# Batched matrix product with a shared weight, then rotary embedding per head

A Trainium2 kernel in Tile, and a series of changes to it. Each change is traced through the code, then its result is given.

The kernel treats the output as 16 groups of four 128-row tiles, casts `x` and `weight` to fp16, transposes each tile on the PE (row tiles) or on DVE (block pairs), and multiplies it by six weight chunks into PSUM. DVE multiplies each PSUM unit by the cosine and signed sine tables in `csn`; Pool, or PE or DVE in the last group, adds the two products with the halves swapped into `ov`, from which SP and ACT store. Row tiles arrive in ten `xs` slots, block pairs in three `xb` slots (SP) or `xh` slots (Pool), and, after the first four row tiles, `pump` issues the SP loads of `x` as casts are emitted; `pool_loads` issues the Pool ones. `Flow.do` orders everything: it records, per string key, the semaphore totals of the last writer and the readers, and `settle` drops a wait that another wait already implies. Each DMA slot has a named semaphore that rises by 16 per DMA.

## The reference

~~~python
import numpy as np
def setup_inputs():
    batch, seq, hidden, n_heads = (16, 512, 768, 12)
    head_dim = hidden // n_heads
    return {'x': np.random.randn(batch, seq, hidden).astype(np.float32), 'weight': np.random.randn(hidden, hidden).astype(np.float32), 'cos': np.random.randn(seq, head_dim).astype(np.float32), 'sin': np.random.randn(seq, head_dim).astype(np.float32), 'n_heads': n_heads}
def reference(x: np.ndarray, weight: np.ndarray, cos: np.ndarray, sin: np.ndarray, n_heads: int) -> np.ndarray:
    batch, seq, hidden = x.shape
    head_dim = hidden // n_heads
    y = np.matmul(x, weight)
    y = y.reshape(batch, seq, n_heads, head_dim)
    y1, y2 = (y[..., :head_dim // 2].copy(), y[..., head_dim // 2:].copy())
    cos_exp = cos[np.newaxis, :, np.newaxis, :].copy()
    sin_exp = sin[np.newaxis, :, np.newaxis, :].copy()
    cos1, cos2 = (cos_exp[..., :head_dim // 2].copy(), cos_exp[..., head_dim // 2:].copy())
    sin1, sin2 = (sin_exp[..., :head_dim // 2].copy(), sin_exp[..., head_dim // 2:].copy())
    out1 = y1 * cos1 - y2 * sin1
    out2 = y2 * cos2 + y1 * sin2
    out = np.concatenate([out1, out2], axis=-1)
    return out.reshape(batch, seq, hidden).astype(np.float32)
import numpy as _np_drawn
_drawn = setup_inputs
def setup_inputs():
    _np_drawn.random.seed(54217700)
    return _drawn()
~~~

## The kernel

This version passes the check below.

~~~python
from contextlib import ExitStack
import numpy as np
import concourse.bass as bass
import concourse.tile as tile
from concourse import mybir
from concourse.bass import ds, ts
from concourse._compat import with_exitstack
FP32 = mybir.dt.float32
FP16 = mybir.dt.float16
MULT = mybir.AluOpType.mult
ADD = mybir.AluOpType.add
class Flow:
    def __init__(self, nc, tc):
        self.nc, self.tc = nc, tc
        self.eng = {
            "pe": nc.tensor, "dve": nc.vector, "act": nc.scalar,
            "pool": nc.gpsimd, "sp": nc.sync,
        }
        self.sems, self.count, self.known, self.order = {}, {}, {}, {}
        self.wrote, self.readby = {}, {}
        self.seen = {e: {} for e in self.eng}
    def sem(self, name):
        if name not in self.sems:
            self.sems[name] = self.tc.alloc_semaphore("f_" + name)
            self.count[name] = 0
        return self.sems[name]
    def do(self, e, make, reads=(), writes=(), dma=None, tick=True, after=0):
        need = {}
        for k in reads:
            for s, v in self.wrote.get(k, {}).items():
                need[s] = max(need.get(s, 0), v)
        for k in writes:
            for d in (self.wrote, self.readby):
                for s, v in d.get(k, {}).items():
                    need[s] = max(need.get(s, 0), v)
        if e == "pe":
            need.pop("pe", None)
            if after:
                need["pe"] = after
        waits = self.settle(e, need)
        for s, v in waits[:-1]:
            self.eng[e].wait_ge(self.sem(s), v)
        i = make(self.eng[e])
        if waits:
            s, v = waits[-1]
            i.wait_op(self.sem(s), v, "sem-ge")
        name, step = (dma, 16) if dma else (e, 1)
        self.sem(name)
        self.order[name] = len(self.order) + sum(self.count.values())
        at = self.count[name] + step
        if tick or dma:
            i.then_inc(self.sems[name], step)
            self.count[name] = at
            self.known[name, at] = dict(self.seen[e])
        for k in reads:
            d = self.readby.setdefault(k, {})
            d[name] = max(d.get(name, 0), at)
        for k in writes:
            self.wrote[k] = {name: at}
            self.readby[k] = {}
        return i
    def settle(self, e, need):
        seen = self.seen[e]
        left = [(s, v) for s, v in need.items() if seen.get(s, 0) < v]
        out = []
        for s, v in left:
            if any(
                (t, u) != (s, v) and self.known.get((t, u), {}).get(s, 0) >= v
                for t, u in left
            ):
                continue
            out.append((s, v))
        for s, v in left:
            seen[s] = max(seen.get(s, 0), v)
            for t, u in self.known.get((s, v), {}).items():
                seen[t] = max(seen.get(t, 0), u)
        return out
    def finish(self, e, keys):
        need = {}
        for k in keys:
            for d in (self.wrote, self.readby):
                for s, v in d.get(k, {}).items():
                    need[s] = max(need.get(s, 0), v)
        need = {s: v for s, v in need.items() if s not in self.eng}
        old = sorted(self.settle(e, need), key=lambda q: -self.order[q[0]])
        for s, v in old[:1] + old[1::2] + old[2::2][::-1]:
            self.eng[e].wait_ge(self.sem(s), v)
@with_exitstack
def kernel_body(
    ctx: ExitStack,
    tc: tile.TileContext,
    x: bass.AP,
    weight: bass.AP,
    cos: bass.AP,
    sin: bass.AP,
    n_heads: int,
    out: bass.AP,
):
    ctx.enter_context(tc.tile_critical(no_gpsimd_drain=True))
    nc = tc.nc
    f = Flow(nc, tc)
    do = f.do
    P = nc.NUM_PARTITIONS
    B, S, H = x.shape
    NH = int(n_heads)
    D = H // NH
    HD = D // 2
    R = 32
    NQ = P // R
    NT = H // (2 * P)
    SB = S // P
    QB = 4
    NG = B * SB // QB
    NTILE = QB * NG
    CHUNKS = [(t, e) for t in range(NT) for e in range(2)]
    LAST = NG - 1
    BLOCKS = {}
    for g in range(5, 14):
        BLOCKS[g, 1] = "pool" if g % 2 == 0 else "sp"
    BLOCKS[LAST, 1] = "sp"
    EARLY = ((2, 1), (3, 1), (4, 1))
    for p in EARLY:
        BLOCKS[p] = "sp"
    def sbuf(name, shape, dt):
        return nc.alloc_sbuf_tensor(name, shape, dt).ap()
    NX, NB, NBH, NC, NCP, NXT, NXP, NOV = 10, 3, 3, 5, 2, 8, 4, 4
    ident = sbuf("ident", [P, P], FP16)
    cold = sbuf("cold", [P, 512], FP16)
    sin_sb = sbuf("sin_sb", [P, SB, D], FP32)
    csn = sbuf("csn", [P, 2, SB, D], FP32)
    w_raw = sbuf("w_raw", [P, NT, 2, H], FP32)
    w_sb = sbuf("w_sb", [P, NT, 2, H], FP16)
    xs_b = [sbuf(f"xs{i}", [P, H], FP32) for i in range(NX)]
    xb_b = [sbuf(f"xb{i}", [P, 2 * H], FP32) for i in range(NB)]
    xh_b = [sbuf(f"xh{i}", [P, 2 * H], FP16) for i in range(NBH)]
    xc_b = [sbuf(f"xc{i}", [P, H], FP16) for i in range(NC)]
    xd_b = [sbuf(f"xd{i}", [P, 2 * H], FP16) for i in range(NCP)]
    xt_b = [sbuf(f"xt{i}", [P, NT, 2, P], FP16) for i in range(NXT)]
    xp_b = [sbuf(f"xp{i}", [P, 2 * H], FP16) for i in range(NXP)]
    tq_mem = sbuf("tq", [P, 6144], FP32)
    w_flat = w_raw.rearrange("p t e n -> p (t e n)")
    W_HOME = [f"wr{t}{h}" for t, h in CHUNKS]
    def products(at, n, lo, hi):
        mem, base, name = (tq_mem, at, "tq") if at < 6144 else (w_flat, at - 6144, "tw")
        keys = {f"{name}{c // 256}" for j in range(2)
                for c in range(base + j * n + lo, base + j * n + hi, 256)}
        v = mem[:, base : base + 2 * n].rearrange("p (j n) -> p j n", j=2)
        return v[:, :, lo:hi], sorted(keys)
    ident32 = sbuf("ident32", [P, P], FP32)
    HOMES0, HOMES, HOMESL = (0, 1024, 3072, 4096), (6144, 0, 3072), (0, 1024, 2048, 3072, 4096, 5120)
    ov_b = [sbuf(f"ov{i}", [P, QB * H], FP32) for i in range(NOV)]
    py = nc.alloc_psum_tensor("py", [P, 6 * 512], FP32).ap()
    pt2 = nc.alloc_psum_tensor("pt", [P, 2, 512], FP32).ap()
    pt_b = [pt2[:, i] for i in range(2)]
    HP = P // 2
    def ring(name, n, state={}):
        k = state.get((id(f), name), 0)
        state[id(f), name] = k + 1
        return k % n
    def copy(e, o, i_):
        return lambda eng: (
            eng.copy(out=o, in_=i_) if e == "act" else eng.tensor_copy(out=o, in_=i_)
        )
    def where(i):
        g, s = divmod(i, QB)
        return QB * (g // SB) + s, g % SB
    def pair_of(i):
        return i // QB, (i % QB) // 2
    def is_block(i):
        return pair_of(i) in BLOCKS
    xs, xc, xT = {}, {}, {}
    def load(i, e="sp"):
        b, r = where(i)
        k = ring("xs", NX)
        xs[i] = k
        do(e, lambda eng: eng.dma_start(
            out=xs_b[k], in_=x[b].rearrange("(p r) h -> r p h", r=SB)[r]),
            writes=[f"xs{k}"], dma=f"xs{k}")
    def load_quarter(gh, q):
        g, h = gh
        b, r = where(g * QB + 2 * h)
        e = BLOCKS[gh]
        src = x[b : b + 2].rearrange("b (j a r) (q k) -> r q a (b j) k", r=SB, a=R, q=NQ)
        if q == 0:
            xs[gh] = ring("xh", NBH) if e == "pool" else ring("xb", NB)
        k = xs[gh]
        name = f"xh{k}" if e == "pool" else f"xb{k}"
        buf = xh_b[k] if e == "pool" else xb_b[k]
        dst = buf.rearrange("p (j k) -> p j k", j=2 * NQ)
        do(e, lambda eng: eng.dma_start(out=dst[ts(q, R)], in_=src[r, q]),
           writes=[f"{name}q{q}"], dma=name)
    wv = weight.rearrange("(p t e) n -> t e p n", t=NT, e=2)
    def load_w(c, e="sp"):
        t, h = c
        do(e, lambda eng: eng.dma_start(out=w_raw[:, t, h], in_=wv[t, h]),
           writes=[f"wr{t}{h}"], dma=f"ov{t}_{1536 * (1 - h)}")
    def cast_w(c, e):
        t, h = c
        do(e, copy(e, w_sb[:, t, h], w_raw[:, t, h]),
           reads=[f"wr{t}{h}"], writes=[f"w{t}{h}"])
    def cast(i, e):
        k = xs[i]
        c = ring("xc", NC)
        xc[i] = c
        do(e, copy(e, xc_b[c].rearrange("p (t m e) -> p t m e", t=NT, e=2),
                   xs_b[k].rearrange("p (m t e) -> p t m e", t=NT, e=2)),
           reads=[f"xs{k}"], writes=[f"xc{c}"])
    def turn(i, e):
        c = xc[i]
        k = ring("pt", 2)
        z = ring("xt", NXT)
        src = xc_b[c].rearrange("p (t m e) -> p t e m", t=NT, e=2)
        pt = pt_b[k].bitcast(FP16)[:, 0:H].rearrange("p (t e m) -> p t e m", t=NT, e=2)
        for t, h in CHUNKS:
            do("pe", lambda eng: eng.transpose(pt[:, t, h, :], src[:, t, h, :], ident),
               reads=[f"xc{c}", "ident"], writes=[f"pt{k}"], tick=(t, h) == CHUNKS[-1])
        do(e, copy(e, xt_b[z], pt), reads=[f"pt{k}"], writes=[f"xt{z}"])
        xT[i] = (lambda t, h: xt_b[z][:, t, h, :], f"xt{z}")
    def turn_rows(i, e):
        c = xc[i]
        z = ring("xt", NXT)
        src = xc_b[c].rearrange("p (t m e) -> p t e m", t=NT, e=2)
        pts = [pt_b[r].bitcast(FP16)[:, 0 : H // 2].rearrange(
            "p (t e m) -> p t e m", t=NT, e=2) for r in range(2)]
        for t, h in CHUNKS:
            for r in range(2):
                rows = ts(r, HP)
                do("pe", lambda eng: eng.transpose(
                    pts[r][:, t, h, :], src[rows, t, h, :], ident[rows, rows]),
                    reads=[f"xc{c}", "ident"], writes=[f"pt{r}"], tick=(t, h) == CHUNKS[-1])
        do(e, copy(e, xt_b[z].rearrange("p t e (r m) -> p r (t e) m", r=2),
                   pt2.bitcast(FP16)[:, :, 0 : H // 2].rearrange("p r (c m) -> p r c m", m=HP)),
           reads=["pt0", "pt1"], writes=[f"xt{z}"])
        xT[i] = (lambda t, h: xt_b[z][:, t, h, :], f"xt{z}")
    def cast_pair(gh, e="act"):
        k = xs[gh]
        c = ring("xd", NCP)
        xc[gh] = c
        do(e, copy(e, xd_b[c].rearrange("p (t j e) -> p t j e", t=NT, e=2),
                   xb_b[k].rearrange("p (j t e) -> p t j e", t=NT, e=2)),
           reads=[f"xb{k}q{q}" for q in range(NQ)], writes=[f"xd{c}"])
    def turn_pair(gh):
        g, h = gh
        z = ring("xp", NXP)
        dst = xp_b[z].bitcast(FP32)
        if BLOCKS[gh] == "pool":
            k = xs[gh]
            src = xh_b[k].bitcast(FP32).rearrange("p (j t) -> p t j", t=NT)
            rd = [f"xh{k}q{q}" for q in range(NQ)]
        else:
            c = xc[gh]
            src, rd = xd_b[c].bitcast(FP32), [f"xd{c}"]
        v = xp_b[z].rearrange("p (t m e) -> p t e m", t=NT, e=2)
        do("dve", lambda eng: eng.transpose(out=dst, in_=src), reads=rd, writes=[f"xp{z}"])
        for s in (0, 1):
            xT[g * QB + 2 * h + s] = (
                lambda t, e, s=s: v[:, t, e, ts(s, P)], f"xp{z}")
    def units(g):
        if g < LAST:
            at = [0, 512, 1536, 2048, 3072] if g < LAST - 3 else range(0, 3073, 512)
            if g == LAST - 3:
                at = [0, 512, 1536, 2048, 2560, 3072]
            return [(c, z, py[:, c:z], [f"ps{b}" for b in range(c // 512, z // 512)], "pool")
                    for c, z in zip(at, at[1:])]
        u = [(0, 512, py[:, 0:512], ["ps0"], "pool")]
        for e in ("hold", "pool") * 3 + ("pool", "pe", "pool", "dve", "dve"):
            b, c = len(u) % 8, u[-1][1]
            w = 128 if e == "dve" else 256
            home = pt_b[b - 6] if 6 <= b else py[:, ts(b, 512)]
            u.append((c, c + w, home[:, 0:w], [f"pt{b - 6}" if 6 <= b else f"ps{b}"], e))
        return u
    def pieces(g, s):
        out_, lo = [], s * H
        for c0, c1, ps, banks, _ in units(g):
            step = 512 if len(banks) > 1 else c1 - c0
            for k, b in enumerate(banks):
                a, z = max(lo, c0 + k * step), min(lo + H, c0 + (k + 1) * step)
                if a < z:
                    out_.append((a, z, ps[:, a - c0 : z - c0], b))
        return out_
    def mm_piece(i, piece, c, start, stop, tick):
        g, s = divmod(i, QB)
        a, z, ps, bank = piece
        get, key = xT[i]
        t, h = c
        do("pe", lambda eng: eng.matmul(
            ps, get(t, h), w_sb[:, t, h, a - s * H : z - s * H], start=start, stop=stop),
            reads=[key, f"w{t}{h}"], writes=[bank], tick=tick)
    LAG = 1024
    closed = {}
    def walk(pair, r):
        g, h = divmod(pair, 2)
        for bank in ((0, 1, 2) if r == 0 else (2, 0, 1)):
            opens = (r == 0) == (bank < 2)
            lo = h * 1536 + bank * 512
            parts = [(lo, lo + 512)] if bank != 1 else [(lo, lo + 256), (lo + 256, lo + 512)]
            for a, z in parts:
                i = g * QB + a // H
                for c in CHUNKS:
                    yield z - a, (g, i, a, z, r, c, opens,
                                  opens and (a, c) == (lo, CHUNKS[0]),
                                  c == CHUNKS[-1], z == lo + 512)
    def one(g, i, a, z, r, c, opens, start, ends, whole):
        s, rows, (t, h), bank = i % QB, ts(r, HP), c, a // 512
        get, key = xT[i]
        after = closed[g, bank] if not opens and c == CHUNKS[0] else 0
        do("pe", lambda eng: eng.matmul(
            py[:, a:z], get(t, h)[rows], w_sb[rows, t, h, a - s * H : z - s * H],
            start=start, stop=not opens and ends and whole, skip_group_check=True),
            reads=[key, f"w{t}{h}"], writes=[f"ps{bank}"], tick=ends, after=after)
        if ends and whole and opens:
            closed[g, bank] = f.count["pe"]
        if ends and whole and not opens:
            ready.setdefault(g, set()).add(bank)
    ready, roped = {}, set()
    lines = [[], []]
    at = [0, LAG]
    def both(upto):
        while True:
            n = [(at[r], r) for r in (0, 1) if lines[r]]
            if not n or min(n)[0] >= upto:
                return
            r = min(n)[1]
            cols, what = lines[r].pop(0)
            at[r] += cols
            one(*what)
            g = what[0]
            for u in units(g):
                k = g, u[0]
                if k not in roped and {b for b in range(u[0] // 512, u[1] // 512)} <= ready.get(g, set()):
                    roped.add(k)
                    rope(g, u)
    ov_of = {}
    late, after_all, tq_of, held = [], [], [0], []
    def rope(g, u):
        c0, c1, ps, banks, adder = u
        w, r = c1 - c0, g % SB
        nh = w // D
        whole = 0 < g and (g, c0 // 1536) < (LAST - 4, 1)
        if adder == "dve":
            home = xs_b[0][:, 0:512].rearrange("p (j n) -> p j n", j=2)
            tq, keys = home[:, :, c0 % 256 : c0 % 256 + w], ["xs0"]
        elif 0 < g < LAST:
            lo = c0 % 1536
            if lo == 0:
                tq_of[0] = HOMES[ring("tq", len(HOMES))]
            tq, keys = products(tq_of[0], 1536, lo, lo + w)
            if tq_of[0] >= 6144:
                keys = keys + W_HOME
        elif held:
            tq, keys = products(held[0], 512, 256, 512)
        else:
            homes = HOMESL if g else HOMES0
            home = homes[ring(f"tq{g}", len(homes))]
            if adder == "hold":
                held.append(home)
            tq, keys = products(home, 512, 0, 256) if adder == "hold" else products(home, w, 0, w)
        do("dve", lambda eng: eng.tensor_tensor(
            out=tq.rearrange("p j (h d) -> p j h d", d=D),
            in0=ps.rearrange("p (h d) -> p h d", d=D)
            .unsqueeze(1).broadcast_to((P, 2, nh, D)),
            in1=csn[:, :, r, :].unsqueeze(2).broadcast_to((P, 2, nh, D)),
            op=MULT), reads=banks + ["csn"], writes=keys)
        if g not in ov_of:
            ov_of[g] = ring("ov", NOV)
        o = ov_of[g]
        if whole:
            if c0 % 1536 == 0:
                return
            c0, w = c0 - 512, 1536
            tq, keys = products(tq_of[0], 1536, 0, 1536)
        if adder == "hold":
            return
        if adder == "dve":
            if c0 % 256 == 0:
                return
            c0, w, tq = c0 - 128, 256, home
        if held:
            c0, w = c0 - 256, 512
            tq, keys = products(held.pop(), 512, 0, 512)
        def add():
            do(adder, lambda eng: eng.tensor_tensor(
                out=ov_b[o][:, ds(c0, w)].rearrange("p (h t d) -> p h t d", t=2, d=HD),
                in0=tq[:, 0].rearrange("p (h t d) -> p h t d", t=2, d=HD),
                in1=tq[:, 1].rearrange("p (h t d) -> p h t d", t=2, d=HD)[:, :, ::-1, :],
                op=ADD), reads=[q for q in keys if q not in W_HOME], writes=[f"ov{o}c{c}" for c in range(c0, c1, 64)])
        def add_pe():
            halves = tq[:, 0], tq[:, 1].rearrange("p (h t d) -> p h t d", t=2, d=HD)[:, :, ::-1, :]
            ps = py[:, 2048 : 2048 + w]
            for j in range(2):
                do("pe", lambda eng: eng.matmul(ps, ident32, halves[j], start=j == 0, stop=j == 1),
                   reads=keys + ["ident32"], writes=["ps4"], tick=j == 1)
            do("act", copy("act", ov_b[o][:, ds(c0, w)], ps), reads=["ps4"],
               writes=[f"ov{o}c{c}" for c in range(c0, c1, 64)])
        if adder == "pe":
            after_all.append(add_pe)
        elif adder == "dve":
            late.append(add)
        else:
            add()
    def store(g, c0, c1, e):
        o = ov_of[g]
        b, r = where(g * QB)
        s0, s1 = c0 // H, -(-c1 // H)
        dst = out.rearrange("b (p r) h -> r p b h", r=SB)[r, :, b + s0 : b + s1]
        src = ov_b[o].rearrange("p (b h) -> p b h", b=QB)[:, s0:s1]
        if (c1 - c0) % H:
            dst = dst[:, 0, c0 - s0 * H : c1 - s0 * H]
            src = src[:, 0, c0 - s0 * H : c1 - s0 * H]
        do(e, lambda eng: eng.dma_start(out=dst, in_=src),
           reads=[f"ov{o}c{c}" for c in range(c0, c1, 64)],
           dma=f"xs{c0 // 256 % NX}" if (c1 - c0) % H else f"ov{o}_{c0}")
    do("dve", lambda eng: eng.memset(cold, 0.0), writes=["cold"])
    do("pool", lambda eng: eng.memset(ident, 0.0), writes=["ident"])
    do("pool", lambda eng: eng.affine_select(
        out=ident, in_=ident, compare_op=mybir.AluOpType.not_equal, fill=1.0,
        base=0, pattern=[[-1, P]], channel_multiplier=1), writes=["ident"])
    do("pool", lambda eng: eng.tensor_copy(out=ident32, in_=ident),
       reads=["ident"], writes=["ident32"])
    order = [0, 1, "w0", 2, "w1", "w2", 3, "w3", "w4", "w5"]
    for k in order:
        if isinstance(k, int):
            load(k)
        else:
            load_w(CHUNKS[int(k[1])])
    do("sp", lambda eng: eng.dma_start(
        out=csn[:, 0], in_=cos.rearrange("(p r) d -> p r d", r=SB)), writes=["cos"], dma="ov3_0")
    do("sp", lambda eng: eng.dma_start(
        out=sin_sb, in_=sin.rearrange("(p r) d -> p r d", r=SB)), writes=["sin"], dma="ov3_1536")
    fetch, quarters = [], []
    soon = [p for p in sorted(BLOCKS) if BLOCKS[p] == "sp" and p not in EARLY]
    for i in range(QB, NTILE):
        if soon and i >= max(max(EARLY)[0] + 1, soon[0][0] - 1) * QB:
            quarters += [(soon[0], q) for q in (0, 2, 1, 3)]
            soon.pop(0)
        if not is_block(i):
            fetch.append(i)
            for _ in range(2 if i == QB * (LAST - 1) else 1):
                if quarters:
                    fetch.append(quarters.pop(0))
        elif pair_of(i) in EARLY:
            fetch += [(pair_of(i), q) for q in ((0, 2), (1, 3))[i % 2]]
        elif quarters and quarters[0][0] == pair_of(i):
            fetch.append(quarters.pop(0))
    fetched = [0]
    xs_used, xb_used = [0], [0]
    xs_sent, xb_sent = [4], [0]
    def pump():
        while fetched[0] < len(fetch):
            j = fetch[fetched[0]]
            if isinstance(j, int):
                if xs_sent[0] - xs_used[0] >= NX:
                    return
                load(j)
                xs_sent[0] += 1
            else:
                if j[1] == 0:
                    if xb_sent[0] - xb_used[0] >= NB:
                        return
                    xb_sent[0] += 1
                load_quarter(*j)
            fetched[0] += 1
    WARM = 12
    warmed = [0]
    def warm(k):
        for _ in range(k):
            b = warmed[0] % 6
            do("pe", lambda eng: eng.matmul(
                py[:, ts(b, 512)], cold[:, 0:P], cold, start=True, stop=warmed[0] < WARM - 6),
                reads=["cold"], writes=[f"ps{b}"], tick=False)
            warmed[0] += 1
    def mm0(i, c):
        last = c == CHUNKS[-1]
        ps = pieces(0, i)
        for p in ps:
            a, z, _, bank = p
            stop = last and (z % 512 == 0)
            mm_piece(i, p, c, False, stop, tick=last or p is ps[-1])
    def castx(i, e):
        cast(i, e)
        xs_used[0] += 1
    U0 = units(0)
    warm(9)
    castx(0, "act")
    turn(0, "dve")
    castx(1, "act")
    warm(3)
    turn(1, "dve")
    castx(2, "act")
    cast_w(CHUNKS[0], "dve")
    for i in (0, 1):
        mm0(i, CHUNKS[0])
    turn(2, "act")
    castx(3, "act")
    for c in CHUNKS[1:3]:
        cast_w(c, "dve")
        for i in (0, 1):
            mm0(i, c)
    for c in CHUNKS[:2]:
        mm0(2, c)
    turn(3, "act")
    mm0(2, CHUNKS[2])
    for c in CHUNKS[3:5]:
        cast_w(c, "dve")
        for i in (0, 1, 2):
            mm0(i, c)
    cast_w(CHUNKS[5], "dve")
    do("dve", lambda eng: eng.tensor_copy(
        out=csn[:, 1, :, 0:HD], in_=sin_sb[:, :, HD:D]), reads=["sin"], writes=["csn1"])
    do("dve", lambda eng: eng.tensor_scalar_mul(
        out=csn[:, 1, :, HD:D], in0=sin_sb[:, :, 0:HD], scalar1=-1.0),
        reads=["sin", "csn1", "cos"], writes=["csn"])
    assert not quarters
    pump()
    rows_on = [False]
    state = {"cast": 4, "turn": 4, "bturn": 0, "pool": 0}
    pairs = sorted(BLOCKS)
    pool_pairs = [p for p in pairs if BLOCKS[p] == "pool"]
    def casts(upto, most=NTILE):
        while state["cast"] < min(upto, NTILE) and most > 0:
            most -= 1
            i = state["cast"]
            state["cast"] += 1
            if not is_block(i):
                castx(i, "act")
            elif i % 2 == 0 and BLOCKS[pair_of(i)] == "sp" and pair_of(i) not in xc:
                cast_pair(pair_of(i))
                xb_used[0] += 1
            pump()
    def turns(upto, most=NTILE):
        while state["turn"] < min(upto, NTILE) and most > 0:
            i = state["turn"]
            state["turn"] += 1
            if not is_block(i):
                most -= 1
                (turn_rows if rows_on[0] else turn)(i, "act")
    def bturns(upto):
        while state["bturn"] < len(pairs):
            gh = pairs[state["bturn"]]
            if gh[0] * QB + 2 * gh[1] >= upto:
                return
            turn_pair(gh)
            state["bturn"] += 1
    def pool_loads(upto):
        while state["pool"] < len(pool_pairs):
            gh = pool_pairs[state["pool"]]
            if gh[0] * QB + 2 * gh[1] >= upto:
                return
            for q in (0, 2, 1, 3):
                load_quarter(gh, q)
            state["pool"] += 1
    stores = {}
    for g in range(LAST):
        for h in (0, 2):
            i = QB * (g + 1) + h
            q = (g, h * H, (h + 2) * H, "act")
            if g < 3:
                i += g + 1
            elif g < LAST - 4:
                i += QB + (1 if g in (3, LAST - 5) else 2)
            elif g < LAST - 2:
                i = QB * (LAST - 2) + 2 * (g - LAST + 4) + h // 2
            else:
                q = q[:3] + ("sp",)
            stores.setdefault(i, []).append(q)
    C_AHEAD, T_AHEAD, B_AHEAD, P_AHEAD = 5, 3, 4, 20
    ROWS = QB * LAST - 2
    for i in (0, 1):
        mm0(i, CHUNKS[5])
    rope(0, U0[0])
    rope(0, U0[1])
    mm0(2, CHUNKS[5])
    rope(0, U0[2])
    casts(6)
    for c in CHUNKS[:3]:
        mm0(3, c)
    turns(5)
    for c in CHUNKS[3:5]:
        mm0(3, c)
    turns(6)
    mm0(3, CHUNKS[5])
    rope(0, U0[3])
    casts(8)
    for i in range(QB, NTILE):
        g, s = divmod(i, QB)
        us = units(g)
        done_to = (s + 1) * H
        rows_on[0] = QB <= i <= QB * LAST
        if i == QB * (LAST - 2) + 2:
            cast_pair((LAST, 1))
            xb_used[0] += 1
        if i < ROWS:
            if s % 2 == 0:
                for r in range(2):
                    lines[r].extend(walk(i // 2, r))
            for n in range(1, 4):
                both((i - QB) * 4608 + n * 1536)
                if n == (1 if i > QB else 2):
                    turns(i + T_AHEAD, 1)
        if i == ROWS:
            both(NTILE * 4608)
        for n, p in enumerate(pieces(g, s)) if i >= ROWS else ():
            a, z, _, bank = p
            if n == 1 and i < QB * LAST:
                turns(i + T_AHEAD, 1)
            for c in CHUNKS:
                mm_piece(i, p, c, c == CHUNKS[0], c == CHUNKS[-1],
                         tick=c == CHUNKS[-1])
            for u in us:
                if u[1] == z:
                    rope(g, u)
        bturns(i + (B_AHEAD if i < QB * (LAST - 2) else 9))
        turns(i + 1 + (T_AHEAD if i > QB else 2), 1)
        casts(i + 1 + (C_AHEAD if i > QB else 4), 1 + i % 2)
        pool_loads(i + P_AHEAD)
        for q in stores.get(i, ()):
            store(*q)
        if g == LAST:
            if s == 2:
                store(g, 0, H, "sp")
            if s == 3:
                store(g, H, 2 * H, "act")
    nc.gpsimd.drain()
    store(LAST, 2 * H, 2048, "sp")
    store(LAST, 2048, 3 * H, "sp")
    for add in after_all + late:
        add()
    store(LAST, 3 * H, 3 * H + 256, "act")
    store(LAST, 3 * H + 256, 3 * H + 512, "sp")
    store(LAST, 3 * H + 512, 4 * H, "sp")
    f.finish("act", [f"ov{o}c{c}" for o in range(NOV) for c in range(0, QB * H, 64)])
_INS = ['x', 'weight', 'cos', 'sin', 'n_heads']
_OUTS = [((16, 512, 768), 'float32')]
_NUMBERS = {'n_heads': 12}
def kernel(**inputs):
    import numpy as _np
    import concourse.bacc as _bacc
    import concourse.tile as _tile
    from concourse import mybir as _mybir
    from concourse.bass_utils import run_bass_kernel_spmd as _run
    nc = _bacc.Bacc("TRN2", target_bir_lowering=False, num_devices=1)
    arrays, args = {}, []
    for name in _INS:
        if name in _NUMBERS:
            args.append(_NUMBERS[name])
            continue
        a = _np.ascontiguousarray(inputs[name])
        if a.dtype.kind in "iu":
            a = a.astype(_np.int64)
        arrays[f"in_{name}_dram"] = a
        args.append(nc.dram_tensor(f"in_{name}_dram", a.shape, _mybir.dt.from_np(a.dtype), kind="ExternalInput").ap())
    for i, (shape, dtype) in enumerate(_OUTS):
        dt = _mybir.dt.from_np(_np.dtype(dtype))
        args.append(nc.dram_tensor(f"out_{i}_dram", shape, dt, kind="ExternalOutput").ap())
    with _tile.TileContext(nc) as tc:
        kernel_body(tc, *args)
    r = _run(nc, [arrays], core_ids=[0])
    got = tuple(r.results[0][f"out_{i}_dram"] for i in range(len(_OUTS)))
    return got[0]
~~~

## The check

Each version is built for the chip and then run in the instruction-level simulator with its race detector on. The run must end, and the outputs must be finite and agree with the reference within bounds. A version can fail by a data race (a PSUM bank conflict among them), a semaphore race, a deadlock, NaN or inf, wrong values, a read of memory that it has not written, or a refusal by the build. The simulator fills memory that was never written with NaN and refuses most reads of bytes that still belong to an earlier tile. Tile gives a tile its slot at its first write; tiles of one tag take their slots in the order in which the code first writes them, while other ready work may be reordered; a deadlock over slots is found when the kernel is built.

## Change 1, to the kernel above

~~~diff
--- before.py
+++ after.py
@@ -116,10 +116,11 @@
     LAST = NG - 1
     BLOCKS = {}
     for g in range(5, 14):
-        BLOCKS[g, 1] = "pool" if g % 2 == 0 else "sp"
+        BLOCKS[g, 1] = "pool" if g % 2 == 0 and g >= 4 else "sp"
     BLOCKS[LAST, 1] = "sp"
-    EARLY = ((2, 1), (3, 1), (4, 1))
-    for p in EARLY:
+    BLOCKS[4, 1] = "pool"
+    DIRECT = ((8, 1), (10, 0), (10, 1), (12, 1))
+    for p in DIRECT:
         BLOCKS[p] = "sp"
     def sbuf(name, shape, dt):
         return nc.alloc_sbuf_tensor(name, shape, dt).ap()
@@ -146,7 +147,7 @@
                 for c in range(base + j * n + lo, base + j * n + hi, 256)}
         v = mem[:, base : base + 2 * n].rearrange("p (j n) -> p j n", j=2)
         return v[:, :, lo:hi], sorted(keys)
-    ident32 = sbuf("ident32", [P, P], FP32)
+    ident32 = w_flat[:, 3072 : 3072 + P]
     HOMES0, HOMES, HOMESL = (0, 1024, 3072, 4096), (6144, 0, 3072), (0, 1024, 2048, 3072, 4096, 5120)
     ov_b = [sbuf(f"ov{i}", [P, QB * H], FP32) for i in range(NOV)]
     py = nc.alloc_psum_tensor("py", [P, 6 * 512], FP32).ap()
@@ -263,9 +264,8 @@
             return [(c, z, py[:, c:z], [f"ps{b}" for b in range(c // 512, z // 512)], "pool")
                     for c, z in zip(at, at[1:])]
         u = [(0, 512, py[:, 0:512], ["ps0"], "pool")]
-        for e in ("hold", "pool") * 3 + ("pool", "pe", "pool", "dve", "dve"):
-            b, c = len(u) % 8, u[-1][1]
-            w = 128 if e == "dve" else 256
+        for e in ("hold", "pool") * 3 + ("dve", "pe", "pool", "dve"):
+            b, c, w = len(u) % 8, u[-1][1], 256
             home = pt_b[b - 6] if 6 <= b else py[:, ts(b, 512)]
             u.append((c, c + w, home[:, 0:w], [f"pt{b - 6}" if 6 <= b else f"ps{b}"], e))
         return u
@@ -332,15 +332,35 @@
                     rope(g, u)
     ov_of = {}
     late, after_all, tq_of, held = [], [], [0], []
+    def rope_split(g, u):
+        c0, c1, ps, banks, _ = u
+        w, r, n = c1 - c0, g % SB, len(late)
+        nh, o = w // D, ov_of[g]
+        kq, ks = ("ps3", "ps5")[n], f"xs{n}"
+        q = py[:, ts((3, 5)[n], 512)][:, 0:w]
+        sn = xs_b[n][:, 0:w]
+        for out_, j, key in ((sn, 1, ks), (q, 0, kq)):
+            do("dve", lambda eng: eng.tensor_tensor(
+                out=out_.rearrange("p (h d) -> p h d", d=D),
+                in0=ps.rearrange("p (h d) -> p h d", d=D),
+                in1=csn[:, j, r, :].unsqueeze(1).broadcast_to((P, nh, D)),
+                op=MULT), reads=banks + ["csn"], writes=[key])
+        def add():
+            do("dve", lambda eng: eng.tensor_tensor(
+                out=ov_b[o][:, ds(c0, w)].rearrange("p (h t d) -> p h t d", t=2, d=HD),
+                in0=q.rearrange("p (h t d) -> p h t d", t=2, d=HD),
+                in1=sn.rearrange("p (h t d) -> p h t d", t=2, d=HD)[:, :, ::-1, :],
+                op=ADD), reads=[kq, ks], writes=[f"ov{o}c{c}" for c in range(c0, c1, 64)])
+        late.append(add)
     def rope(g, u):
         c0, c1, ps, banks, adder = u
         w, r = c1 - c0, g % SB
         nh = w // D
         whole = 0 < g and (g, c0 // 1536) < (LAST - 4, 1)
         if adder == "dve":
-            home = xs_b[0][:, 0:512].rearrange("p (j n) -> p j n", j=2)
-            tq, keys = home[:, :, c0 % 256 : c0 % 256 + w], ["xs0"]
-        elif 0 < g < LAST:
+            rope_split(g, u)
+            return
+        if 0 < g < LAST:
             lo = c0 % 1536
             if lo == 0:
                 tq_of[0] = HOMES[ring("tq", len(HOMES))]
@@ -371,10 +391,6 @@
             tq, keys = products(tq_of[0], 1536, 0, 1536)
         if adder == "hold":
             return
-        if adder == "dve":
-            if c0 % 256 == 0:
-                return
-            c0, w, tq = c0 - 128, 256, home
         if held:
             c0, w = c0 - 256, 512
             tq, keys = products(held.pop(), 512, 0, 512)
@@ -394,8 +410,8 @@
                writes=[f"ov{o}c{c}" for c in range(c0, c1, 64)])
         if adder == "pe":
             after_all.append(add_pe)
-        elif adder == "dve":
-            late.append(add)
+            late.pop(0)()
+            late.append(lambda: None)
         else:
             add()
     def store(g, c0, c1, e):
@@ -415,8 +431,6 @@
     do("pool", lambda eng: eng.affine_select(
         out=ident, in_=ident, compare_op=mybir.AluOpType.not_equal, fill=1.0,
         base=0, pattern=[[-1, P]], channel_multiplier=1), writes=["ident"])
-    do("pool", lambda eng: eng.tensor_copy(out=ident32, in_=ident),
-       reads=["ident"], writes=["ident32"])
     order = [0, 1, "w0", 2, "w1", "w2", 3, "w3", "w4", "w5"]
     for k in order:
         if isinstance(k, int):
@@ -428,9 +442,9 @@
     do("sp", lambda eng: eng.dma_start(
         out=sin_sb, in_=sin.rearrange("(p r) d -> p r d", r=SB)), writes=["sin"], dma="ov3_1536")
     fetch, quarters = [], []
-    soon = [p for p in sorted(BLOCKS) if BLOCKS[p] == "sp" and p not in EARLY]
+    soon = [p for p in sorted(BLOCKS) if BLOCKS[p] == "sp" and p not in DIRECT]
     for i in range(QB, NTILE):
-        if soon and i >= max(max(EARLY)[0] + 1, soon[0][0] - 1) * QB:
+        if soon and i >= max(2, soon[0][0] - 1) * QB:
             quarters += [(soon[0], q) for q in (0, 2, 1, 3)]
             soon.pop(0)
         if not is_block(i):
@@ -438,7 +452,7 @@
             for _ in range(2 if i == QB * (LAST - 1) else 1):
                 if quarters:
                     fetch.append(quarters.pop(0))
-        elif pair_of(i) in EARLY:
+        elif pair_of(i) in DIRECT:
             fetch += [(pair_of(i), q) for q in ((0, 2), (1, 3))[i % 2]]
         elif quarters and quarters[0][0] == pair_of(i):
             fetch.append(quarters.pop(0))
@@ -610,6 +624,9 @@
                 if u[1] == z:
                     rope(g, u)
         bturns(i + (B_AHEAD if i < QB * (LAST - 2) else 9))
+        if i == 2 * QB:
+            do("pool", lambda eng: eng.tensor_copy(out=ident32, in_=ident),
+               reads=["ident"], writes=["ident32", "wr20"])
         turns(i + 1 + (T_AHEAD if i > QB else 2), 1)
         casts(i + 1 + (C_AHEAD if i > QB else 4), 1 + i % 2)
         pool_loads(i + P_AHEAD)
@@ -621,8 +638,8 @@
             if s == 3:
                 store(g, H, 2 * H, "act")
     nc.gpsimd.drain()
+    store(LAST, 2048, 3 * H, "sp")
     store(LAST, 2 * H, 2048, "sp")
-    store(LAST, 2048, 3 * H, "sp")
     for add in after_all + late:
         add()
     store(LAST, 3 * H, 3 * H + 256, "act")
~~~

The change moves `ident32` into `w_raw`'s storage with a later copy, reassigns the block pairs with a four-pair `DIRECT` list, and gives the last group's "dve" units to `rope_split`. Two things are to be checked: whether each `xb` slot is refilled only after `cast_pair` has read the pair it holds, and whether `rope_split`'s products in `ps3`, `ps5`, `xs0` and `xs1` survive until their adds.

`(9,1)` is in `soon`, so its quarters enter `fetch` from `i = 32`; `(8,1)`, in `DIRECT`, enters at `i = 34`. `ring("xb", NB)` is called for (5,1), (7,1), (9,1), (8,1), (10,0), (10,1) and gives slots 0, 1, 2, 0, 1, 2. `casts` goes by tile: (5,1), (7,1), (8,1), and (9,1) only at tile 38. `pump` compares counts alone: once (8,1) is cast, 5 sent less 3 used is below `NB`, so (10,1) takes slot 2 while (9,1) lies there uncast.

No reader of `xb2q0` is recorded, so SP waits only for `xb2` at 16, although four quarters raise it to 64. The Trainium skill's page "DMA: Bandwidth & Descriptors" says increments of DMAs in flight on one semaphore mix, so 16 does not prove that quarter 0 landed. The refill also destroys (9,1).

In `rope_split`, `len(late)` is 0, then 1, selecting `ps3`/`xs0` and `ps5`/`xs1`. The last matmuls into those banks and the last row loads into those slots precede it, so the products survive.

Verdict: it fails with a semaphore race.

Result: the version failed with a semaphore race.

~~~text
SemaphoreRace: SP (I-1222) waits for semaphore $126 f_xb2 >= 16, which can be met by SP (I-493) (incremented it to 16) and also by SP (I-800) (incremented it to 64): on hardware the wait may pass after either.
~~~

## Change 2, to the kernel above

~~~diff
--- before.py
+++ after.py
@@ -116,11 +116,8 @@
     LAST = NG - 1
     BLOCKS = {}
     for g in range(5, 14):
-        BLOCKS[g, 1] = "pool" if g % 2 == 0 else "sp"
+        BLOCKS[g, 1] = "pool" if g % 2 == 0 and g >= 4 else "sp"
     BLOCKS[LAST, 1] = "sp"
-    EARLY = ((2, 1), (3, 1), (4, 1))
-    for p in EARLY:
-        BLOCKS[p] = "sp"
     def sbuf(name, shape, dt):
         return nc.alloc_sbuf_tensor(name, shape, dt).ap()
     NX, NB, NBH, NC, NCP, NXT, NXP, NOV = 10, 3, 3, 5, 2, 8, 4, 4
@@ -146,7 +143,7 @@
                 for c in range(base + j * n + lo, base + j * n + hi, 256)}
         v = mem[:, base : base + 2 * n].rearrange("p (j n) -> p j n", j=2)
         return v[:, :, lo:hi], sorted(keys)
-    ident32 = sbuf("ident32", [P, P], FP32)
+    ident32 = w_flat[:, 3072 : 3072 + P]
     HOMES0, HOMES, HOMESL = (0, 1024, 3072, 4096), (6144, 0, 3072), (0, 1024, 2048, 3072, 4096, 5120)
     ov_b = [sbuf(f"ov{i}", [P, QB * H], FP32) for i in range(NOV)]
     py = nc.alloc_psum_tensor("py", [P, 6 * 512], FP32).ap()
@@ -193,7 +190,7 @@
     def load_w(c, e="sp"):
         t, h = c
         do(e, lambda eng: eng.dma_start(out=w_raw[:, t, h], in_=wv[t, h]),
-           writes=[f"wr{t}{h}"], dma=f"ov{t}_{1536 * (1 - h)}")
+           writes=[f"wr{t}{h}"], dma=f"ov{t}_0" if h else f"xb{t}")
     def cast_w(c, e):
         t, h = c
         do(e, copy(e, w_sb[:, t, h], w_raw[:, t, h]),
@@ -428,9 +425,9 @@
     do("sp", lambda eng: eng.dma_start(
         out=sin_sb, in_=sin.rearrange("(p r) d -> p r d", r=SB)), writes=["sin"], dma="ov3_1536")
     fetch, quarters = [], []
-    soon = [p for p in sorted(BLOCKS) if BLOCKS[p] == "sp" and p not in EARLY]
+    soon = [p for p in sorted(BLOCKS) if BLOCKS[p] == "sp"]
     for i in range(QB, NTILE):
-        if soon and i >= max(max(EARLY)[0] + 1, soon[0][0] - 1) * QB:
+        if soon and i >= max(2, soon[0][0] - 1) * QB:
             quarters += [(soon[0], q) for q in (0, 2, 1, 3)]
             soon.pop(0)
         if not is_block(i):
@@ -438,8 +435,6 @@
             for _ in range(2 if i == QB * (LAST - 1) else 1):
                 if quarters:
                     fetch.append(quarters.pop(0))
-        elif pair_of(i) in EARLY:
-            fetch += [(pair_of(i), q) for q in ((0, 2), (1, 3))[i % 2]]
         elif quarters and quarters[0][0] == pair_of(i):
             fetch.append(quarters.pop(0))
     fetched = [0]
@@ -610,6 +605,9 @@
                 if u[1] == z:
                     rope(g, u)
         bturns(i + (B_AHEAD if i < QB * (LAST - 2) else 9))
+        if i == 2 * QB:
+            do("pool", lambda eng: eng.tensor_copy(out=ident32, in_=ident),
+               reads=["ident"], writes=["ident32", "wr20"])
         turns(i + 1 + (T_AHEAD if i > QB else 2), 1)
         casts(i + 1 + (C_AHEAD if i > QB else 4), 1 + i % 2)
         pool_loads(i + P_AHEAD)
~~~

The change drops the `EARLY` pairs, places `ident32` in `w_flat`, adds a copy into it at `i == 2 * QB`, and moves half of the weight loads to `xb{t}` semaphores. Two things are to be checked: whether every write of `ident32` is ordered against the load and cast of `wr20`, and whether `load_quarter` increments `xb{t}` only after the weight load counted there has landed.

`w_raw` holds chunk (t, h) at column `t * 1536 + h * 768`, so `ident32 = w_flat[:, 3072 : 3072 + P]` is the first 128 columns of `wr20`. Three instructions write those bytes: the early Pool `tensor_copy` with `writes=["ident32"]`, the SP load of `CHUNKS[4]` with key `wr20`, and the new copy at `i == 2 * QB` with both keys.

`do` finds dependences by key only. The new copy names `wr20` and therefore follows the DVE cast. The early copy does not, and SP issues its weight loads with no wait on Pool, so the copy and the DMA into `w_raw` are two unordered writes of the same bytes. If the copy lands second, `cast_w` reads identity values as weights.

The first quarter on an `xb` semaphore, (5,1) q0, follows `load(16)` on SP. That load reuses `xs6` and waits for ACT's cast of tile 6, which comes after `turn(4, "act")`, whose transposes follow matmuls that needed all six casts. This place holds; the early copy breaks the first.

Verdict: it fails with a data race.

Result: the version failed with a data race.

~~~text
RaceCondition: Single-core race (core 0)
WRITE(w_raw) without proper synchronization with prior op WRITE(w_raw) which is Pool instruction #8, but this WRITE is only synchronized with Pool instructions through #4. The current op is SDMA packets on HWDGE queue of SP (qSPDynamicHW) engines 0,1,2,3,4,5,6,7,8,9,10,11,12,13,14,15 (#8 on engine 0).
Prior Instruction I-62 :  PL TensorCopy wait:S[f_pool]>=2 out=[dt.float32@w_raw_set+3072:[[4608, 128], [1, 128]]] in=[dt.float16@ident_set:[[128, 128], [1, 128]]]  update:S[f_pool]++1
Current Instruction I-71 :  SP DMACopy out=[dt.float32@w_raw_set+3072:[[4608, 128], [1, 768]]] in=[dt.float32@in_weight_dram_set+3072:[[4608, 128], [1, 768]]] queue=qSPDynamicHW mode=Copy oob_is_err=True cce_op=AluOpType.bypass single_packet=False ant_dge_precooked=True  update:S[f_xb2]+=16
~~~

## Change 3, to the kernel above

~~~diff
--- before.py
+++ after.py
@@ -116,10 +116,11 @@
     LAST = NG - 1
     BLOCKS = {}
     for g in range(5, 14):
-        BLOCKS[g, 1] = "pool" if g % 2 == 0 else "sp"
+        BLOCKS[g, 1] = "pool" if g % 2 == 0 and g >= 4 else "sp"
     BLOCKS[LAST, 1] = "sp"
-    EARLY = ((2, 1), (3, 1), (4, 1))
-    for p in EARLY:
+    BLOCKS[4, 1] = "pool"
+    DIRECT = ((8, 0), (8, 1), (9, 1), (10, 0), (10, 1), (11, 1), (12, 1), (13, 1))
+    for p in DIRECT:
         BLOCKS[p] = "sp"
     def sbuf(name, shape, dt):
         return nc.alloc_sbuf_tensor(name, shape, dt).ap()
@@ -146,7 +147,7 @@
                 for c in range(base + j * n + lo, base + j * n + hi, 256)}
         v = mem[:, base : base + 2 * n].rearrange("p (j n) -> p j n", j=2)
         return v[:, :, lo:hi], sorted(keys)
-    ident32 = sbuf("ident32", [P, P], FP32)
+    ident32 = w_flat[:, 3072 : 3072 + P]
     HOMES0, HOMES, HOMESL = (0, 1024, 3072, 4096), (6144, 0, 3072), (0, 1024, 2048, 3072, 4096, 5120)
     ov_b = [sbuf(f"ov{i}", [P, QB * H], FP32) for i in range(NOV)]
     py = nc.alloc_psum_tensor("py", [P, 6 * 512], FP32).ap()
@@ -263,9 +264,8 @@
             return [(c, z, py[:, c:z], [f"ps{b}" for b in range(c // 512, z // 512)], "pool")
                     for c, z in zip(at, at[1:])]
         u = [(0, 512, py[:, 0:512], ["ps0"], "pool")]
-        for e in ("hold", "pool") * 3 + ("pool", "pe", "pool", "dve", "dve"):
-            b, c = len(u) % 8, u[-1][1]
-            w = 128 if e == "dve" else 256
+        for e in ("hold", "pool") * 3 + ("dve", "pe", "pool", "dve"):
+            b, c, w = len(u) % 8, u[-1][1], 256
             home = pt_b[b - 6] if 6 <= b else py[:, ts(b, 512)]
             u.append((c, c + w, home[:, 0:w], [f"pt{b - 6}" if 6 <= b else f"ps{b}"], e))
         return u
@@ -332,15 +332,35 @@
                     rope(g, u)
     ov_of = {}
     late, after_all, tq_of, held = [], [], [0], []
+    def rope_split(g, u):
+        c0, c1, ps, banks, _ = u
+        w, r, n = c1 - c0, g % SB, len(late)
+        nh, o = w // D, ov_of[g]
+        kq, ks = ("ps3", "ps5")[n], f"xs{n}"
+        q = py[:, ts((3, 5)[n], 512)][:, 0:w]
+        sn = xs_b[n][:, 0:w]
+        for out_, j, key in ((sn, 1, ks), (q, 0, kq)):
+            do("dve", lambda eng: eng.tensor_tensor(
+                out=out_.rearrange("p (h d) -> p h d", d=D),
+                in0=ps.rearrange("p (h d) -> p h d", d=D),
+                in1=csn[:, j, r, :].unsqueeze(1).broadcast_to((P, nh, D)),
+                op=MULT), reads=banks + ["csn"], writes=[key])
+        def add():
+            do("dve", lambda eng: eng.tensor_tensor(
+                out=ov_b[o][:, ds(c0, w)].rearrange("p (h t d) -> p h t d", t=2, d=HD),
+                in0=q.rearrange("p (h t d) -> p h t d", t=2, d=HD),
+                in1=sn.rearrange("p (h t d) -> p h t d", t=2, d=HD)[:, :, ::-1, :],
+                op=ADD), reads=[kq, ks], writes=[f"ov{o}c{c}" for c in range(c0, c1, 64)])
+        late.append(add)
     def rope(g, u):
         c0, c1, ps, banks, adder = u
         w, r = c1 - c0, g % SB
         nh = w // D
         whole = 0 < g and (g, c0 // 1536) < (LAST - 4, 1)
         if adder == "dve":
-            home = xs_b[0][:, 0:512].rearrange("p (j n) -> p j n", j=2)
-            tq, keys = home[:, :, c0 % 256 : c0 % 256 + w], ["xs0"]
-        elif 0 < g < LAST:
+            rope_split(g, u)
+            return
+        if 0 < g < LAST:
             lo = c0 % 1536
             if lo == 0:
                 tq_of[0] = HOMES[ring("tq", len(HOMES))]
@@ -371,10 +391,6 @@
             tq, keys = products(tq_of[0], 1536, 0, 1536)
         if adder == "hold":
             return
-        if adder == "dve":
-            if c0 % 256 == 0:
-                return
-            c0, w, tq = c0 - 128, 256, home
         if held:
             c0, w = c0 - 256, 512
             tq, keys = products(held.pop(), 512, 0, 512)
@@ -394,8 +410,8 @@
                writes=[f"ov{o}c{c}" for c in range(c0, c1, 64)])
         if adder == "pe":
             after_all.append(add_pe)
-        elif adder == "dve":
-            late.append(add)
+            late.pop(0)()
+            late.append(lambda: None)
         else:
             add()
     def store(g, c0, c1, e):
@@ -415,8 +431,6 @@
     do("pool", lambda eng: eng.affine_select(
         out=ident, in_=ident, compare_op=mybir.AluOpType.not_equal, fill=1.0,
         base=0, pattern=[[-1, P]], channel_multiplier=1), writes=["ident"])
-    do("pool", lambda eng: eng.tensor_copy(out=ident32, in_=ident),
-       reads=["ident"], writes=["ident32"])
     order = [0, 1, "w0", 2, "w1", "w2", 3, "w3", "w4", "w5"]
     for k in order:
         if isinstance(k, int):
@@ -428,9 +442,9 @@
     do("sp", lambda eng: eng.dma_start(
         out=sin_sb, in_=sin.rearrange("(p r) d -> p r d", r=SB)), writes=["sin"], dma="ov3_1536")
     fetch, quarters = [], []
-    soon = [p for p in sorted(BLOCKS) if BLOCKS[p] == "sp" and p not in EARLY]
+    soon = [p for p in sorted(BLOCKS) if BLOCKS[p] == "sp" and p not in DIRECT]
     for i in range(QB, NTILE):
-        if soon and i >= max(max(EARLY)[0] + 1, soon[0][0] - 1) * QB:
+        if soon and i >= max(2, soon[0][0] - 1) * QB:
             quarters += [(soon[0], q) for q in (0, 2, 1, 3)]
             soon.pop(0)
         if not is_block(i):
@@ -438,7 +452,7 @@
             for _ in range(2 if i == QB * (LAST - 1) else 1):
                 if quarters:
                     fetch.append(quarters.pop(0))
-        elif pair_of(i) in EARLY:
+        elif pair_of(i) in DIRECT:
             fetch += [(pair_of(i), q) for q in ((0, 2), (1, 3))[i % 2]]
         elif quarters and quarters[0][0] == pair_of(i):
             fetch.append(quarters.pop(0))
@@ -610,6 +624,9 @@
                 if u[1] == z:
                     rope(g, u)
         bturns(i + (B_AHEAD if i < QB * (LAST - 2) else 9))
+        if i == 2 * QB:
+            do("pool", lambda eng: eng.tensor_copy(out=ident32, in_=ident),
+               reads=["ident"], writes=["ident32", "wr20"])
         turns(i + 1 + (T_AHEAD if i > QB else 2), 1)
         casts(i + 1 + (C_AHEAD if i > QB else 4), 1 + i % 2)
         pool_loads(i + P_AHEAD)
@@ -621,8 +638,8 @@
             if s == 3:
                 store(g, H, 2 * H, "act")
     nc.gpsimd.drain()
+    store(LAST, 2048, 3 * H, "sp")
     store(LAST, 2 * H, 2048, "sp")
-    store(LAST, 2048, 3 * H, "sp")
     for add in after_all + late:
         add()
     store(LAST, 3 * H, 3 * H + 256, "act")
~~~

The change moves `ident32` into `w_raw`'s storage with a later copy, replaces `EARLY` by an eight-pair `DIRECT` list, and gives the last group's "dve" units to `rope_split`. Two things are to be checked: whether pairs take `xb` slots in the order in which `cast_pair` frees them, and whether `late` gives each `rope_split` call its own scratch and runs its add before the matching store.

`soon` now holds (5,1), (7,1) and (15,1); the eight `DIRECT` pairs enter `fetch` at their own tiles. Quarter 0 is thus issued for (5,1), (7,1), (8,0), (8,1), (9,1), (10,0), (10,1), (11,1), (12,1), (13,1), (15,1), taking slots 0, 1, 2 in turn. `casts` goes by ascending tile, and (15,1) is cast separately at `i = 54`, after (13,1). Both orders are equal. `pump` issues pair n, counted from 0, only when n minus `xb_used[0]` is below 3, so pair n − 3, the slot's holder, has been cast. SP then waits for that ACT cast, which already covers the slot's full DMA total.

The last group's "dve" units are 2048–2304 and 2816–3072. At the first `len(late)` is 0, giving `ps3` and `xs0`. The "pe" unit at 2304 runs `late.pop(0)()` and appends a no-op, so at the second the length is 1, giving `ps5` and `xs1`. The first add is emitted inside the loop, ahead of `store(LAST, 2048, 3 * H, "sp")`; the second runs in `after_all + late`, ahead of the store from `3 * H + 512`. The copy into `ident32` lists `wr20` in its writes, so it follows the DVE cast of that chunk, and `products` at home 6144 stays below column 3072 of `w_flat`.

Verdict: it passes the check.

Result: the version passed the check.

## Change 4, on top of change 3

~~~diff
--- before.py
+++ after.py
@@ -194,7 +194,7 @@
     def load_w(c, e="sp"):
         t, h = c
         do(e, lambda eng: eng.dma_start(out=w_raw[:, t, h], in_=wv[t, h]),
-           writes=[f"wr{t}{h}"], dma=f"ov{t}_{1536 * (1 - h)}")
+           writes=[f"wr{t}{h}"], dma=f"ov{t}_0" if h else f"xb{t}")
     def cast_w(c, e):
         t, h = c
         do(e, copy(e, w_sb[:, t, h], w_raw[:, t, h]),
~~~

The change makes `load_w` count the `h == 0` weight chunks on `xb{t}` instead of `ov{t}_1536`. Two things are to be checked: whether each weight load on `xb{t}` has landed before `load_quarter` first increments that semaphore, and whether the waits of `cast_w` and `cast_pair` use totals that include both kinds of load.

The first quarter in `fetch` is (5,1) q0, directly behind `load(16)` on SP. Tile 16 reuses `xs6`, so SP first waits for ACT's cast of tile 6. On ACT that cast, in `casts(8)`, follows the copy of `turn(4, "act")`, which waits for transposes that PE issues behind `mm0(2, CHUNKS[5])`. The Trainium skill's page "TensorE: Matmul & The Clock Gate" says matmuls start and complete in program order. That `mm0` needs DVE's cast of `CHUNKS[5]`, the last of the six weight casts. So the waits of all three `h == 0` casts on `xb0`, `xb1` and `xb2` have passed before SP issues a quarter.

`count` keeps one total per semaphore name. The weight load brings `xb{t}` to 16, and `cast_w` waits for 16 while nothing else has been issued there. The slot's first four quarters bring it to 32, 48, 64 and 80. `cast_pair` reads all four quarter keys and waits for the largest total, 80, which needs all five DMAs complete. Later fills continue from that total, so both kinds of load are counted.

Verdict: it passes the check.

Result: the version passed the check.

## Change 5, on top of change 3

~~~diff
--- before.py
+++ after.py
@@ -119,7 +119,7 @@
         BLOCKS[g, 1] = "pool" if g % 2 == 0 and g >= 4 else "sp"
     BLOCKS[LAST, 1] = "sp"
     BLOCKS[4, 1] = "pool"
-    DIRECT = ((8, 0), (8, 1), (9, 1), (10, 0), (10, 1), (11, 1), (12, 1), (13, 1))
+    DIRECT = ((8, 1), (9, 1), (10, 0), (10, 1), (11, 1), (12, 1), (13, 1))
     for p in DIRECT:
         BLOCKS[p] = "sp"
     def sbuf(name, shape, dt):
~~~

The change removes `(8, 0)` from `DIRECT`, so tiles 32 and 33 go through `load`, `cast` and the PE transposes instead of a block pair. Two things are to be checked: whether the remaining pairs still take `xb` slots in the order in which they are cast, and whether `pump` has issued the loads of tiles 32 and 33 into free `xs` slots before `castx` reads them.

With (8,0) gone, quarter 0 is issued for (5,1), (7,1), (8,1), (9,1), (10,0), (10,1), (11,1), (12,1), (13,1), (15,1) on slots 0, 1, 2 in turn. `casts` takes the pairs by ascending tile, and (15,1) follows at `i = 54`, when (13,1) is already cast. Pair n, counted from 0, is issued only when n − `xb_used[0]` is below 3. By then pair n − 3 has been cast, and it is the holder of the slot being taken.

Row tiles are 0–17, 20, 21, 24, 25, 28, 29, then 32 and 33, which are loads 24 and 25 and take `xs4` and `xs5`. The previous holders are tiles 14 and 15. `pump` issues load 24 only with at least 15 casts done and load 25 with at least 16, so both holders have been cast. After `castx(29)` the used count is 24, so `pump` is not stopped at either load; the earlier quarters of (7,1) are within `NB`. Both loads precede `castx(32)` in emission, and that cast waits for `xs4`'s third total, 48.

Verdict: it passes the check.

Result: the version passed the check.

## Change 6, on top of change 3

This one passes the check and is taken as given; a later change starts from it.

~~~diff
--- before.py
+++ after.py
@@ -391,6 +391,10 @@
             tq, keys = products(tq_of[0], 1536, 0, 1536)
         if adder == "hold":
             return
+        if adder == "dve":
+            if c0 % 256 == 0:
+                return
+            c0, w, tq = c0 - 128, 256, home
         if held:
             c0, w = c0 - 256, 512
             tq, keys = products(held.pop(), 512, 0, 512)
~~~

## Change 7, to the kernel above

~~~diff
--- before.py
+++ after.py
@@ -116,11 +116,8 @@
     LAST = NG - 1
     BLOCKS = {}
     for g in range(5, 14):
-        BLOCKS[g, 1] = "pool" if g % 2 == 0 else "sp"
+        BLOCKS[g, 1] = "pool" if g % 2 == 0 and g >= 4 else "sp"
     BLOCKS[LAST, 1] = "sp"
-    EARLY = ((2, 1), (3, 1), (4, 1))
-    for p in EARLY:
-        BLOCKS[p] = "sp"
     def sbuf(name, shape, dt):
         return nc.alloc_sbuf_tensor(name, shape, dt).ap()
     NX, NB, NBH, NC, NCP, NXT, NXP, NOV = 10, 3, 3, 5, 2, 8, 4, 4
@@ -146,7 +143,7 @@
                 for c in range(base + j * n + lo, base + j * n + hi, 256)}
         v = mem[:, base : base + 2 * n].rearrange("p (j n) -> p j n", j=2)
         return v[:, :, lo:hi], sorted(keys)
-    ident32 = sbuf("ident32", [P, P], FP32)
+    ident32 = w_flat[:, 3072 : 3072 + P]
     HOMES0, HOMES, HOMESL = (0, 1024, 3072, 4096), (6144, 0, 3072), (0, 1024, 2048, 3072, 4096, 5120)
     ov_b = [sbuf(f"ov{i}", [P, QB * H], FP32) for i in range(NOV)]
     py = nc.alloc_psum_tensor("py", [P, 6 * 512], FP32).ap()
@@ -193,7 +190,7 @@
     def load_w(c, e="sp"):
         t, h = c
         do(e, lambda eng: eng.dma_start(out=w_raw[:, t, h], in_=wv[t, h]),
-           writes=[f"wr{t}{h}"], dma=f"ov{t}_{1536 * (1 - h)}")
+           writes=[f"wr{t}{h}"], dma=f"ov{t}_0" if h else f"xb{t}")
     def cast_w(c, e):
         t, h = c
         do(e, copy(e, w_sb[:, t, h], w_raw[:, t, h]),
@@ -415,8 +412,6 @@
     do("pool", lambda eng: eng.affine_select(
         out=ident, in_=ident, compare_op=mybir.AluOpType.not_equal, fill=1.0,
         base=0, pattern=[[-1, P]], channel_multiplier=1), writes=["ident"])
-    do("pool", lambda eng: eng.tensor_copy(out=ident32, in_=ident),
-       reads=["ident"], writes=["ident32"])
     order = [0, 1, "w0", 2, "w1", "w2", 3, "w3", "w4", "w5"]
     for k in order:
         if isinstance(k, int):
@@ -428,9 +423,9 @@
     do("sp", lambda eng: eng.dma_start(
         out=sin_sb, in_=sin.rearrange("(p r) d -> p r d", r=SB)), writes=["sin"], dma="ov3_1536")
     fetch, quarters = [], []
-    soon = [p for p in sorted(BLOCKS) if BLOCKS[p] == "sp" and p not in EARLY]
+    soon = [p for p in sorted(BLOCKS) if BLOCKS[p] == "sp"]
     for i in range(QB, NTILE):
-        if soon and i >= max(max(EARLY)[0] + 1, soon[0][0] - 1) * QB:
+        if soon and i >= max(2, soon[0][0] - 1) * QB:
             quarters += [(soon[0], q) for q in (0, 2, 1, 3)]
             soon.pop(0)
         if not is_block(i):
@@ -438,8 +433,6 @@
             for _ in range(2 if i == QB * (LAST - 1) else 1):
                 if quarters:
                     fetch.append(quarters.pop(0))
-        elif pair_of(i) in EARLY:
-            fetch += [(pair_of(i), q) for q in ((0, 2), (1, 3))[i % 2]]
         elif quarters and quarters[0][0] == pair_of(i):
             fetch.append(quarters.pop(0))
     fetched = [0]
~~~

The change drops the `EARLY` pairs, places `ident32` in `w_flat`, deletes the copy that filled it, and moves half of the weight loads to `xb{t}` semaphores. Two things are to be checked: whether each weight load on `xb{t}` has landed before `load_quarter` increments that semaphore, and whether `ident32` holds an identity matrix when `add_pe` reads it.

SP issues (5,1) q0, the first quarter on an `xb` semaphore, directly after `load(16)`. That load reuses `xs6` and waits for ACT's cast of tile 6. The cast follows `turn(4, "act")` on ACT, whose transposes stand behind `mm0(2, CHUNKS[5])` on PE, and that matmul needs the last of DVE's six weight casts. Every weight load on `xb{t}` has therefore landed and been consumed before a quarter increments the semaphore.

`ident32` is columns 3072–3199 of `w_flat`, the start of chunk `wr20`. `load_w(CHUNKS[4])` fills it with weight rows 6p + 4. `products` at home 6144 uses `w_flat` columns 0–3071 only, so the weights stay there. With the copy deleted, `add_pe` passes these weights to `eng.matmul(ps, ident32, halves[j], ...)`.

Each output row then becomes a weighted sum over all 128 partitions instead of that row's own value. The bytes are initialised, so nothing is NaN. The last group's columns 2304–2559, which are columns 0–255 of batch 15 at every fourth position, are stored wrong.

Verdict: it gives wrong values.

Result: the version gave wrong values.

~~~text
output 0 (16, 512, 768): relative error 8.172e-01 (under 2e-2 is asked for); farthest at (15, 339, 214): -2711.60791015625 for -2.4788851737976074
~~~

## Change 8, on top of change 6

~~~diff
--- before.py
+++ after.py
@@ -119,7 +119,7 @@
         BLOCKS[g, 1] = "pool" if g % 2 == 0 and g >= 4 else "sp"
     BLOCKS[LAST, 1] = "sp"
     BLOCKS[4, 1] = "pool"
-    DIRECT = ((8, 0), (8, 1), (9, 1), (10, 0), (10, 1), (11, 1), (12, 1), (13, 1))
+    DIRECT = ((8, 1), (9, 1), (10, 0), (10, 1), (11, 1), (12, 1), (13, 1))
     for p in DIRECT:
         BLOCKS[p] = "sp"
     def sbuf(name, shape, dt):
~~~

The change removes `(8, 0)` from `DIRECT`, which turns tiles 32 and 33 into row tiles loaded one by one. Two things are to be checked: whether the `xc` and `xt` rings keep the data of tiles 32 and 33 until their last reader, and whether the slots that `load_quarter` takes in `xb` are free under the count that `pump` keeps.

Tiles 32 and 33 become row tiles number 24 and 25, counted from 0. Iteration i casts tile i + 5 and turns tile i + 3, so they are cast in iterations 27 and 28 into `xc4` and `xc0` and transposed in 29 and 30. The next users of those `xc` slots are rows 29 and 30, tiles 45 and 48, cast in iterations 40 and 43. In the `xt` ring of eight they take slots 0 and 1. `walk(16, r)` is queued at `i = 32`, and the second line, 1024 columns behind, finishes in iteration 34. Slots 0 and 1 are rewritten for tiles 52 and 53 in iterations 49 and 50.

Quarter 0 is issued for (5,1), (7,1), (8,1), (9,1), (10,0), (10,1), (11,1), (12,1), (13,1), (15,1), each on the next of slots 0, 1, 2. The casts have the same order, with (15,1) last at `i = 54`. `pump` admits pair n only with n − `xb_used[0]` below 3, so pair n − 3, which held the slot, is cast and SP waits on its ACT count.

Verdict: it passes the check.

Result: the version passed the check.

## Change 9, to the kernel above

~~~diff
--- before.py
+++ after.py
@@ -146,7 +146,7 @@
                 for c in range(base + j * n + lo, base + j * n + hi, 256)}
         v = mem[:, base : base + 2 * n].rearrange("p (j n) -> p j n", j=2)
         return v[:, :, lo:hi], sorted(keys)
-    ident32 = sbuf("ident32", [P, P], FP32)
+    ident32 = w_flat[:, 3072 : 3072 + P]
     HOMES0, HOMES, HOMESL = (0, 1024, 3072, 4096), (6144, 0, 3072), (0, 1024, 2048, 3072, 4096, 5120)
     ov_b = [sbuf(f"ov{i}", [P, QB * H], FP32) for i in range(NOV)]
     py = nc.alloc_psum_tensor("py", [P, 6 * 512], FP32).ap()
@@ -193,7 +193,7 @@
     def load_w(c, e="sp"):
         t, h = c
         do(e, lambda eng: eng.dma_start(out=w_raw[:, t, h], in_=wv[t, h]),
-           writes=[f"wr{t}{h}"], dma=f"ov{t}_{1536 * (1 - h)}")
+           writes=[f"wr{t}{h}"], dma=f"ov{t}_0" if h else f"xb{t}")
     def cast_w(c, e):
         t, h = c
         do(e, copy(e, w_sb[:, t, h], w_raw[:, t, h]),
@@ -415,8 +415,6 @@
     do("pool", lambda eng: eng.affine_select(
         out=ident, in_=ident, compare_op=mybir.AluOpType.not_equal, fill=1.0,
         base=0, pattern=[[-1, P]], channel_multiplier=1), writes=["ident"])
-    do("pool", lambda eng: eng.tensor_copy(out=ident32, in_=ident),
-       reads=["ident"], writes=["ident32"])
     order = [0, 1, "w0", 2, "w1", "w2", 3, "w3", "w4", "w5"]
     for k in order:
         if isinstance(k, int):
@@ -428,9 +426,9 @@
     do("sp", lambda eng: eng.dma_start(
         out=sin_sb, in_=sin.rearrange("(p r) d -> p r d", r=SB)), writes=["sin"], dma="ov3_1536")
     fetch, quarters = [], []
-    soon = [p for p in sorted(BLOCKS) if BLOCKS[p] == "sp" and p not in EARLY]
+    soon = [p for p in sorted(BLOCKS) if BLOCKS[p] == "sp"]
     for i in range(QB, NTILE):
-        if soon and i >= max(max(EARLY)[0] + 1, soon[0][0] - 1) * QB:
+        if soon and i >= max(2, soon[0][0] - 1) * QB:
             quarters += [(soon[0], q) for q in (0, 2, 1, 3)]
             soon.pop(0)
         if not is_block(i):
@@ -438,8 +436,6 @@
             for _ in range(2 if i == QB * (LAST - 1) else 1):
                 if quarters:
                     fetch.append(quarters.pop(0))
-        elif pair_of(i) in EARLY:
-            fetch += [(pair_of(i), q) for q in ((0, 2), (1, 3))[i % 2]]
         elif quarters and quarters[0][0] == pair_of(i):
             fetch.append(quarters.pop(0))
     fetched = [0]
@@ -610,6 +606,9 @@
                 if u[1] == z:
                     rope(g, u)
         bturns(i + (B_AHEAD if i < QB * (LAST - 2) else 9))
+        if i == 2 * QB:
+            do("pool", lambda eng: eng.tensor_copy(out=ident32, in_=ident),
+               reads=["ident"], writes=["ident32", "wr20"])
         turns(i + 1 + (T_AHEAD if i > QB else 2), 1)
         casts(i + 1 + (C_AHEAD if i > QB else 4), 1 + i % 2)
         pool_loads(i + P_AHEAD)
~~~

The change places `ident32` in `w_flat` with its copy at `i == 2 * QB`, feeds the `EARLY` pairs through `soon`, and moves half of the weight loads to `xb{t}` semaphores. Two things are to be checked: whether the copy into `ident32` follows the last read of `wr20`, and whether each weight load on `xb{t}` has landed before `load_quarter` increments that semaphore.

`wr20` is read by `cast_w(CHUNKS[4], ...)` on DVE, emitted before the loop. The copy at `i == 2 * QB` lists `wr20` in its writes, so Pool waits for the DVE count recorded on that key, which is that cast or a later DVE write. The copy follows the last read.

(2,1) is now first in `soon`, with threshold `max(2, 1) * 4 = 8`, so `fetch` runs 4, 5, 6, 7, 8, then (2,1) q0. Four loads have been sent and four used, so the first `pump()` emits all of these. Tiles 4–8 go into fresh slots `xs4`–`xs8`, and key `xb0q0` has no earlier writer. SP therefore reaches q0 without a wait, behind the weight loads in issue order only.

The load of `CHUNKS[0]` takes `xb0` to 16 and q0 takes it to 32. DVE's `cast_w(CHUNKS[0], "dve")` waits for 16. By the Trainium skill's page "DMA: Bandwidth & Descriptors", both DMAs' engine completions add to that count, so 16 can be reached with part of the weight chunk missing.

Verdict: it fails with a semaphore race.

Result: the version failed with a semaphore race.

~~~text
SemaphoreRace: DVE (I-104) waits for semaphore $104 f_xb0 >= 16, which can be met by SP (I-64) (incremented it to 16) and also by SP (I-163) (incremented it to 32): on hardware the wait may pass after either.
~~~
